# A change to a kernel

A Trainium2 kernel in raw Bass. Each change is traced through the code before it is run; then its result is given, and at the end why.

## The inputs

From the reference program:

~~~python
D_MODEL = 1024
BATCH = 1
SEQ = 1024
DEPTH = 1
CHUNK = 64
Q_BLOCK = 128
D_MIX = D_MODEL
GLA_WIDTH = D_MIX // 2
GLA_HEADS = 4
GLA_DV = GLA_WIDTH // GLA_HEADS
GLA_DK = GLA_DV // 2
GLA_LOWRANK = 16
GLA_TAU = 16.0
DIFF_WIDTH = D_MIX - GLA_WIDTH
DIFF_HEADS = 4
DIFF_DV = DIFF_WIDTH // DIFF_HEADS
DIFF_DQK = DIFF_DV // 2
ROPE_DIM = DIFF_DQK // 4
ROPE_THETA = 500000.0
MEM_LEN = 256
CROSS_HEADS = 4
CROSS_DH = D_MODEL // CROSS_HEADS
EPS = 1e-6
GLA_QK = GLA_HEADS * GLA_DK
DIFF_QK = DIFF_HEADS * 2 * DIFF_DQK
IN_SPLITS = (GLA_QK, GLA_QK, GLA_WIDTH, GLA_WIDTH, GLA_LOWRANK,
             DIFF_QK, DIFF_QK, DIFF_WIDTH, DIFF_WIDTH)
D_IN = 2 * GLA_QK + 2 * GLA_WIDTH + GLA_LOWRANK + 2 * DIFF_QK + 2 * DIFF_WIDTH
kernel_name = "hybrid_gla_diffattn_parallel_heads"
_drawn_inputs = setup_inputs
def setup_inputs(seed: int = 0) -> dict:
    key = jax.random.key(seed)
    ks = jax.random.split(key, 24)
    f32 = jnp.float32
    nrm = lambda k, shape, scale: jax.random.normal(k, shape, f32) * scale
    x = jax.random.normal(ks[0], (BATCH, SEQ, D_MODEL), f32)
    mem = jax.random.normal(ks[1], (BATCH, MEM_LEN, D_MODEL), f32)
    start = jax.random.randint(ks[2], (BATCH, 1), 0, 1024, dtype=jnp.int32)
    positions = (start + jnp.arange(SEQ, dtype=jnp.int32)[None, :]).astype(jnp.int32)
    return {
        "x": x,
        "mem": mem,
        "positions": positions,
        "norm_mix_w": 1.0 + nrm(ks[3], (DEPTH, D_MODEL), 0.02),
        "w_in": nrm(ks[4], (DEPTH, D_MODEL, D_IN), D_MODEL ** -0.5),
        "w_alpha2": nrm(ks[5], (DEPTH, GLA_LOWRANK, GLA_QK), GLA_LOWRANK ** -0.5),
        "b_alpha2": nrm(ks[6], (DEPTH, GLA_QK), 0.1),
        "gla_norm_w": 1.0 + nrm(ks[7], (DEPTH, GLA_DV), 0.02),
        "lam_q1": nrm(ks[8], (DEPTH, DIFF_DQK), 0.1),
        "lam_k1": nrm(ks[9], (DEPTH, DIFF_DQK), 0.1),
        "lam_q2": nrm(ks[10], (DEPTH, DIFF_DQK), 0.1),
        "lam_k2": nrm(ks[11], (DEPTH, DIFF_DQK), 0.1),
        "diff_norm_w": 1.0 + nrm(ks[12], (DEPTH, DIFF_DV), 0.02),
        "w_out": nrm(ks[13], (DEPTH, D_MIX, D_MODEL), D_MIX ** -0.5),
        "norm_cross_w": 1.0 + nrm(ks[14], (DEPTH, D_MODEL), 0.02),
        "norm_mem_w": 1.0 + nrm(ks[15], (DEPTH, D_MODEL), 0.02),
        "w_cq": nrm(ks[16], (DEPTH, D_MODEL, D_MODEL), D_MODEL ** -0.5),
        "w_ckv": nrm(ks[17], (DEPTH, D_MODEL, 2 * D_MODEL), D_MODEL ** -0.5),
        "w_co": nrm(ks[18], (DEPTH, D_MODEL, D_MODEL), D_MODEL ** -0.5),
        "final_norm_w": 1.0 + nrm(ks[19], (D_MODEL,), 0.02),
    }
def setup_inputs(seed=0):
    import zlib
    import numpy as np
    out = dict(_drawn_inputs(seed))
    spreads = {}
    factors = {'norm_mix_w': 3.011,
     'b_alpha2': 3.294,
     'gla_norm_w': 7.163,
     'lam_k1': 8.0,
     'lam_q2': 8.0,
     'diff_norm_w': 8.0,
     'norm_cross_w': 8.0,
     'norm_mem_w': 8.0,
     'final_norm_w': 2.838}
    for name, (base, spread) in spreads.items():
        noise = np.random.default_rng([zlib.crc32(name.encode()), seed]).standard_normal(out[name].shape)
        drawn = base * np.exp(spread * noise) if base else spread * noise
        out[name] = __import__('jax').numpy.asarray(drawn.astype(out[name].dtype))
    for name, factor in factors.items():
        out[name] = (out[name] * factor).astype(out[name].dtype)
    return out
~~~

## The kernel

This version passes the check below. Parts that the changes do not touch are left out, as marked.

~~~python
import math
from contextlib import ExitStack
import numpy as np
from concourse import mybir
F32 = mybir.dt.float32
F32R = mybir.dt.float32r
BF16 = mybir.dt.bfloat16
I32 = mybir.dt.int32
U32 = mybir.dt.uint32
ALU = mybir.AluOpType
ACT = mybir.ActivationFunctionType
AX = mybir.AxisListType
P = 128
S, D, M = 1024, 1024, 256
TT, KT, MT = S // P, D // P, M // P
EPS = 1e-6
CH = 64
GH, GDK, GDV, RANK = 4, 64, 128, 16
DH_N, DQK, DV = 4, 64, 128
XH, XD = 4, 256
ROPE, THETA = 16, 500000.0
LAM_INIT = 0.8 - 0.6 * math.exp(0.0)
NPAIR = GH // 2
NCH = S // CH
GLA_STEPS, DIFF_STEPS = NPAIR * TT, DH_N * TT
NEG = -1e30
C_GQ, C_GK, C_GV, C_GG, C_GA, C_DQ = 0, 256, 512, 1024, 1536, 1552
WC = 512
NW = 13
NRAW = 4
NSTAGE = 4
NV = 11
GROUPS = [("gqk",)] + [("gla", p) for p in range(NPAIR)] + [("diff", h) for h in range(DH_N)]
GROUPS += [("ck", 0), ("ck", 1), ("cv", 0), ("cv", 1), ("out", 0), ("out", 1)]
GROUPS += [("cq", 0), ("cq", 1), ("cq", 0), ("co", 0), ("co", 1), ("cq", 1), ("co", 0), ("co", 1)]
def group_stages():
    use = [[("G0", n, k) for n in range(2) for k in range(KT)]]
    use += [[("proj", p * TT + t) for t in range(TT)] for p in range(NPAIR)]
    use += [[("proj", GLA_STEPS + h * TT + t) for t in range(TT)] for h in range(DH_N)]
    use += [[("K", 4 * g + c) for c in range(4)] for g in range(2)]
    use += [[("V", g, m) for m in range(MT)] for g in range(2)]
    use += [[("X", g, t) for t in range(TT)] for g in range(2)]
    asked = [[[("Q", half, 2 * g + c // 2, c % 2) for c in range(4)] for g in range(2)] for half in range(2)]
    mapped = [[[("C", half, g, t) for t in range(TT // 2)] for g in range(2)] for half in range(2)]
    return use + [*asked[0], asked[1][0], *mapped[0], asked[1][1], *mapped[1]]
def stages():
    def tr(t):
        return [("tr", t, 0), ("tr", t, 1)]
    plan = [("zeros",), ("sq", 0), ("scale", 0), ("vec",), ("sq", 1), ("scale", 1), *tr(0), ("w", 0), ("sq", 2), ("scale", 2)]
# ... lines 50 to 61 left out
        if s:
            plan.append(("ovar", s - 1))
        plan.extend([("sc", s), ("kv", s)])
        if s + 1 < GLA_STEPS:
            plan.extend([("qk", s + 1), ("kdT", s + 1)])
        if s:
            plan.append(("ofin", s - 1))
        plan.extend([("proj", s + 1), ("o", s)])
    plan.extend([("ovar", GLA_STEPS - 1), ("proj", GLA_STEPS + 1), ("ofin", GLA_STEPS - 1), ("TQK", 0)])
    for i in range(DIFF_STEPS):
        if i >= 2:
            plan.append(("pvvar", i - 2))
        plan.append(("S", i))
        if i >= 2:
            plan.append(("pvfin", i - 2))
        if i + 1 < DIFF_STEPS:
            plan.append(("TQK", i + 1))
        plan.append(("comb", i))
        if i + 2 < DIFF_STEPS:
            plan.append(("proj", GLA_STEPS + i + 2))
        if i == DIFF_STEPS - 1:
            plan.append(("K", 0))
        if i:
            plan.append(("PV", i - 1))
        plan.extend(("T", i, g) for g in range(i % TT // 4 + 1))
    last = DIFF_STEPS - 1
    plan.extend([("pvvar", last - 1), ("K", 1), ("pvfin", last - 1), ("K", 2), ("PV", last), ("pvvar", last)])
    plan.extend([("pvfin", last), ("Ke", 0)])
    plan.extend([("loadm", 0), ("loadm", 1), ("K", 3), ("Ke", 1), ("Ke", 2), ("Ke", 3)])
    fill = [[("K", c), ("Ke", c)] for c in range(4, 8)] + [[("V", g, m)] for g in range(2) for m in range(MT)]
    for t in range(TT):
        plan.extend(fill[t])
        plan.extend(("MT", t, kk) for kk in range(2))
        if t + 2 < TT:
            plan.append(("loadm", t + 2))
    plan.extend(("loadx", t) for t in range(TT))
    plan.append(("loadw",))
# ... lines 99 to 104 left out
    def query(u, d):
        return ("Q", u // XH, u % XH, d)
    def split(u, d):
        return ("Qe", u // XH, u % XH, d)
    def head(kind, u):
        return (kind, u // XH, u % XH)
    def turned(u):
        return [(*head("PT", u), m) for m in range(MT)]
    def mixed_values(u):
        return [(*head("O", u), d) for d in range(2)]
    def attend(u):
        plan.extend([query(u + 1, 0), head("SC", u)] + (turned(u - 1) if u % XH else []))
        plan.extend([split(u + 1, 0), head("soft", u), query(u + 1, 1), split(u + 1, 1)])
        plan.extend(mixed_values(u - 1) if u % XH else [])
# ... lines 119 to 121 left out
    last = XH - 1
# ... lines 123 to 132 left out
    last = 2 * XH - 1
    plan.extend([head("SC", last), *turned(last - 1), head("soft", last), ("Ca", 1, 0, 0), *mixed_values(last - 1)])
    plan.extend([("Ca", 1, 0, 1), *turned(last), ("Ca", 1, 0, 2), *mixed_values(last)])
    plan.extend(("C", 1, 0, t) for t in range(4))
    for t in range(4):
        plan.extend([("C", 1, 1, t), ("fin", 4 + t)])
    return plan
def with_weights(plan):
    use = group_stages()
    place = {stage: n for n, stage in enumerate(plan)}
    def behind(stage):
        n = place[stage]
        if stage[0] == "proj":
            ends = ("o",) if stage[1] <= GLA_STEPS else ("T",)
            while n + 1 < len(plan) and not (plan[n][0] in ends and plan[n + 1][0] not in ends):
                n += 1
        elif stage[0] == "Q":
            n = place[("Qe", *stage[1:])]
        return plan[n]
    after = {}
    for g in range(2, len(use)):
        before = use[g - 1]
        early = NW - KT
        for k in range(KT):
            where = before[(k + 1) * len(before) // (early + 1)] if k < early and len(before) > 4 else (
                before[min(k // 2, len(before) - 2)] if k < early else before[-1])
            after.setdefault(behind(where), []).append(("w", g * KT + k))
    out = []
    for stage in plan:
        out.append(stage)
        out.extend(sorted(after.get(stage, [])))
    order = [stage[1] for stage in out if stage[0] == "w"]
    assert order == sorted(order)
    return out
PLAN = with_weights(stages())
SEEN = {}
NTH = {}
for _stage in PLAN:
    SEEN[_stage[0]] = SEEN.get(_stage[0], 0) + 1
    NTH[_stage] = SEEN[_stage[0]]
def at(kind, *which):
    return NTH[(kind, *which)]
def rings(kinds):
    out = {}
    for stage in PLAN:
        if stage[0] in kinds:
            out[stage] = len(out)
    return out
TR = rings({"TQK", "T", "MT", "HT", "PT"})
PJ = rings({"K", "V", "X", "Q", "O", "C"})
PJ_BANKS = (0, 2, 3, 1)
GROUP_OF = {stage: g for g, use in enumerate(group_stages()) for stage in use}
FIRST_USE = {use[0] for use in group_stages()} | {("Ca", 1, 0, 0)}
LAST_USE = {use[-1] for use in group_stages()}
SPLIT = rings({"Ke", "V", "Qe", "O"})
def late_banks():
    bank = {stage: PJ_BANKS[n % 4] for stage, n in PJ.items()}
    a, b, c, d = (PJ_BANKS[(PJ[("Q", 1, XH - 1, 0)] + n) % 4] for n in range(4))
# ... lines 191 to 194 left out
    for stage, n in zip(later, (c, d, b, a, 4)):
        bank[stage] = n
    before, held = {}, {}
    for stage in PLAN:
        if stage[0] == "Ca":
            stage = ("C", *stage[1:])
        if stage in PJ and stage not in before:
# ... lines 202 to 204 left out
LATE_BANK, LATE_BEFORE = late_banks()
def new_states(s):
    n = 2 * (s % TT) + 1
    return [n, n + 1] if n + 1 < NCH else [n]
def state_no(s, n):
    return s // TT * (NCH - 1) + n
def wait(eng, sem, value):
    if value > 0:
        eng.wait_ge(sem, value)
def build(nc, a, out):
    with ExitStack() as ctx:
        def sb(name, shape, dt=F32, stack=ctx):
            return stack.enter_context(nc.sbuf_tensor(name, shape, dt))
        def sem(name):
            return ctx.enter_context(nc.semaphore(name))
        bank0 = ctx.enter_context(nc.psum_tensor("bank0", [P, 512], F32))
        bank1 = ctx.enter_context(nc.psum_tensor("bank1", [P, 512], F32))
        wide = ctx.enter_context(nc.psum_tensor("banks2to5", [P, 4, 512], F32))
        last2 = ctx.enter_context(nc.psum_tensor("banks6to7", [P, 2, 512], F32))
# ... lines 224 to 229 left out
        ident = sb("ident", [P, P])
# ... lines 231 to 277 left out
        qkT_hi = sb("qkT_hi", [P, 2, S], F32R, part1)
        qkT_lo = sb("qkT_lo", [P, 2, S], F32R, part1)
# ... lines 280 to 333 left out
        mixed = nc.dram_tensor("mixed", (S, D), F32, kind="Internal").ap()
# ... lines 335 to 359 left out
        prep_dve = sem("gla_zeros")
        qk_act, qk_dve = sem("gla_qk_hi"), sem("gla_qk_lo")
        kd_pe, kd_act, kd_dve = sem("kendT_pe"), sem("kendT_hi"), sem("kendT_lo")
        pj_pe, pj_act, pj_dve = sem("proj_pe"), sem("proj_act"), sem("proj_dve")
        sc_pe, sc_cp, sc_act, sc_dve = sem("gla_scores_pe"), sem("gla_masked"), sem("gla_scores_hi"), sem("gla_scores_lo")
        kv_pe, st_dve, st_act, stl_dve = sem("gla_kv_pe"), sem("state_ready"), sem("state_hi"), sem("state_lo")
        o_pe, o_sum, o_act, o_dve, o_pool, of_dve = (sem(n) for n in (
            "gla_out_pe", "gla_out_summed", "gla_out_squares", "gla_out_var", "gla_out_rsqrt", "gla_out_done"))
        ring_pe, ring_act, ring_dve = sem("turned_pe"), sem("turned_hi"), sem("turned_lo")
        s_pe, s_max, s_act, s_dve = sem("scores_pe"), sem("scores_max"), sem("scores_exp"), sem("maps_combined")
        pv_pe, pv_sum, pv_act, pv_dve, pv_pool, pf_dve = (sem(n) for n in (
            "pv_pe", "pv_summed", "pv_squares", "pv_var", "pv_rsqrt", "pv_done"))
        pr_pe, pr_act, pr_dve = sem("late_proj_pe"), sem("late_proj_hi"), sem("late_proj_done")
        n_act, n_dve, n_pool = sem("res_squares"), sem("res_var"), sem("res_rsqrt")
        x_pe, x_max, x_act, x_dve = sem("cross_pe"), sem("cross_max"), sem("cross_exp"), sem("cross_probs")
        f_act, f_dve, f_pool, fo_dve = sem("fin_squares"), sem("fin_var"), sem("fin_rsqrt"), sem("fin_out")
        w_in = a["w_in"][0].rearrange("(k p) n -> k p n", p=P)
        w_of = {n: a[n][0].rearrange("(k p) n -> k p n", p=P) for n in ("w_out", "w_cq", "w_ckv", "w_co")}
        def weight_tile(n):
# ... lines 379 to 397 left out
            return w_of["w_co"][k, :, at0:at0 + WC], None
        def cols(t, n=1):
            return slice(t * P, (t + n) * P)
        def input_dest(t, kk):
            hi, lo, c = (actT_hi, actT_lo, cols(t)) if t < TT else (memT_hi, memT_lo, cols(t - TT))
            return hi[:, 4 * kk:4 * kk + 4, c], lo[:, 4 * kk:4 * kk + 4, c]
        def ring_job(stage):
            kind, *w = stage
            ps = banks[6 + TR[stage] % 2]
            if kind == "TQK":
                c = cols(w[0] % TT)
                return qkT_hi[:, :, c], qkT_lo[:, :, c], ps[:, 0:256].rearrange("p (j c) -> p j c", j=2)
            if kind == "T":
                i, g = w
                n = min(4, i % TT + 1 - 4 * g)
                ps = ps[:, 0:n * P].rearrange("p (j c) -> p j c", j=n)
                return prT_hi[:, 4 * g:4 * g + n, :], prT_lo[:, 4 * g:4 * g + n, :], ps
            if kind == "PT":
                return cpT_hi[:, w[2], :], cpT_lo[:, w[2], :], ps
            t, kk = w
            c = cols(t if kind == "MT" else t % 4)
            return (actT_hi[:, 4 * kk:4 * kk + 4, c], actT_lo[:, 4 * kk:4 * kk + 4, c],
                    ps.rearrange("p (j c) -> p j c", j=4))
        def late_job(stage):
            kind, *w = stage
            ps = banks[LATE_BANK[stage]]
            if kind == "K":
                return ck_hi[:, w[0], :], ck_lo[:, w[0], :], ps[:, 0:M], None
            if kind == "V":
                c = slice(WC * w[0], WC * w[0] + WC)
                return cv_hi[:, w[1], c], cv_lo[:, w[1], c], ps, None
            if kind == "Q":
                return cq_hi[:, w[2], :], cq_lo[:, w[2], :], ps, XD ** -0.5
            d = 2 * w[1] + w[2]
            return actT_hi[:, d, 512:1024], actT_lo[:, d, 512:1024], ps, None
        block = ctx.enter_context(nc.Block())
        @block.sync
        def _(sp):
            def load_input(t):
                src = a["x"][0, cols(t), :] if t < TT else a["mem"][0, cols(t - TT), :]
                sp.dma_start(stage_in[:, t % NSTAGE, :], src).then_inc(d_stage[t % NSTAGE], 16)
            def load_weight(n):
                if n < len(GROUPS) * KT:
                    src, _ = weight_tile(n)
                    dst = w_raw[:, n % NRAW, :]
                    if len(src.shape) == 3:
                        dst = dst.rearrange("p (j c) -> p j c", j=src.shape[1])
                    sp.dma_start(dst, src).then_inc(d_raw[n % NRAW], 16)
# ... lines 446 to 469 left out
            for stage in PLAN:
# ... lines 471 to 487 left out
                elif kind == "pvfin":
                    i = w[0]
                    h, t = divmod(i, TT)
                    sp.wait_ge(pf_dve, at("pvfin", i))
                    sp.dma_start(mixed[cols(t), GH * GDV + P * h:GH * GDV + P * h + P],
                                 mix_out[:, P * (i % 4):P * (i % 4) + P]).then_inc(d_mixd[i % 4], 16)
                elif kind == "loadm":
                    t = w[0]
                    if t == 0:
                        for j in range(2):
                            sp.wait_ge(d_mixg[j], 16 * GLA_STEPS // 2)
                        for j in range(4):
                            sp.wait_ge(d_mixd[j], 16 * DIFF_STEPS // 4)
                    else:
                        if t >= 2:
                            sp.wait_ge(ring_pe, TR[("MT", t - 2, 1)] + 1)
                    sp.dma_start((tile_a, tile_b)[t % 2][:, :], mixed[cols(t), :]).then_inc(d_tile[t % 2], 16)
                elif kind == "loadx":
                    if w[0] == 0:
                        sp.wait_ge(pr_pe, PJ[("V", 1, MT - 1)] + 1)
                    sp.dma_start(x_res[:, w[0], :], a["x"][0, cols(w[0]), :]).then_inc(d_xres[w[0]], 16)
                elif kind == "loadw":
                    sp.wait_ge(ring_pe, TR[("MT", TT - 1, 1)] + 1)
                    sp.dma_start(tile_b[:, :], a["final_norm_w"].partition_broadcast(P)).then_inc(d_fw, 16)
                elif kind == "fin":
# ... lines 513 to 527 left out
            def rsqrt(dst, src, n, sem_in, value, sem_out):
                pool.wait_ge(sem_in, value)
                pool.tensor_tensor(dst, src, neg_half[:, 0:n], ALU.pow).then_inc(sem_out, 1)
# ... lines 531 to 548 left out
        def _(act):
            steps = [0]
            def then_wait(ins):
                steps[0] += 1
                ins.then_inc(act_step, 1)
                act.wait_ge(act_step, steps[0])
            squared = []
            def square(src, total, sem_done, value):
                if squared:
                    act.wait_ge(*squared.pop())
                n = src.shape[-1]
                act.activation(junk[:, 0:n], src, ACT.Square, accum_out=total).then_inc(sem_done, 1)
                squared.append((sem_done, value))
            def copy(dst, src, scale=1.0):
                return act.activation(dst, src, ACT.Copy, scale=scale)
            for stage in PLAN:
# ... lines 565 to 573 left out
                elif kind == "tr":
                    hi, _ = input_dest(*w)
                    act.wait_ge(tr_pe, at(*stage))
                    ps = banks[w[1]].rearrange("p (j c) -> p j c", j=4)
                    copy(hi, ps).then_inc(tr_act, 1)
                elif kind == "w":
                    n = w[0]
                    act.wait_ge(d_raw[n % NRAW], 16 * (n // NRAW + 1))
                    wait(act, w_used, n - NW + 1)
                    if n == 0:
                        act.wait_ge(vec_dve, 1)
# ... lines 585 to 587 left out
                    copy(w_hi[:, n % NW, :], w_raw[:, n % NRAW, :],
                         1.0 if scale is None else scale).then_inc(w_act, 1)
                elif kind == "gate":
                    n = w[0]
# ... lines 592 to 609 left out
                elif kind == "qk":
# ... lines 611 to 618 left out
                    copy(q_hi[:, s % 2, 0:4:3, :], q_dec[:, p, cols(t)].rearrange("p (j c) -> p j c", j=2))
                    copy(k_hi[:, s % 2, :], k_inv[:, p, cols(t)]).then_inc(qk_act, 1)
                elif kind == "kdT":
                    s = w[0]
                    act.wait_ge(kd_pe, s + 1)
                    if s >= 2:
                        act.wait_ge(kv_pe, at("kv", s - 2))
                    copy(ke_hi[:, s % 2, :], bank1[:, 0:P]).then_inc(kd_act, 1)
                elif kind == "proj" and w[0] < GLA_STEPS:
                    s = w[0]
# ... lines 629 to 635 left out
                elif kind == "sc":
                    s = w[0]
                    act.wait_ge(sc_cp, s + 1)
                    if s:
                        act.wait_ge(o_pe, at("o", s - 1))
                    copy(sc_hi[:, :, :], sc_f[:, :, :]).then_inc(sc_act, 1)
                elif kind == "kv":
                    s = w[0]
                    for n in new_states(s):
                        act.wait_ge(st_dve, state_no(s, n))
                        if s >= 2:
                            act.wait_ge(o_pe, at("o", s - 2))
                        copy(st2[:, n % 4, 0, :], state[:, n % 2, :]).then_inc(st_act, 1)
                elif kind == "o":
                    s = w[0]
                    act.wait_ge(o_sum, s + 1)
                    for hh in range(2):
                        square(o_f[:, s % 2, hh, :], sq_o[:, s % 2, hh:hh + 1], o_act, 2 * s + hh + 1)
                elif kind == "proj":
                    s = w[0]
                    i = s - GLA_STEPS
                    act.wait_ge(pj_pe, s + 1)
                    if i >= 2:
                        act.wait_ge(ring_pe, TR[("TQK", i - 2)] + 1)
                    copy(qk_tok[:, i % 2, :, ROPE:DQK],
                         bank0[:, 0:256].rearrange("p (j c) -> p j c", j=4)[:, :, ROPE:DQK])
                    wait(act, pv_pe, i - NV + TT)
                    copy(dv2[:, i % NV, 0, :], bank0[:, 256:384])
                    act.wait_ge(pj_dve, s)
                    act.activation(tanh_g[:, 0:P], bank0[:, 384:512], ACT.Tanh, scale=0.5).then_inc(pj_act, 1)
                elif kind in ("TQK", "T", "MT", "HT", "PT"):
                    act.wait_ge(ring_pe, TR[stage] + 1)
                    if stage == ("TQK", 0):
                        act.wait_ge(qk_dve, GLA_STEPS)
                        act.wait_ge(kd_pe, GLA_STEPS)
                    elif kind == "TQK":
                        act.wait_ge(s_pe, w[0])
                    elif stage == ("T", 0, 0):
                        act.wait_ge(of_dve, GLA_STEPS)
                    elif kind == "T":
                        act.wait_ge(pv_pe, w[0])
                    elif kind == "MT":
                        act.wait_ge(pj_pe, GLA_STEPS + DIFF_STEPS)
                    elif kind == "HT":
                        act.wait_ge(pr_pe, PJ[("X", 1, w[0])] + 1 if w[0] < 4 else PJ[("Q", 0, 3, 1)] + 1)
                    elif w[1] or w[0]:
                        prev = ("O", w[0], w[1] - 1, 1) if w[1] else ("O", 0, XH - 1, 1)
                        act.wait_ge(pr_pe, PJ[prev] + 1)
                    hi, _, ps = ring_job(stage)
                    copy(hi, ps).then_inc(ring_act, 1)
                elif kind == "S":
                    i = w[0]
                    n = P * (i % TT + 1)
                    act.wait_ge(s_max, i + 1)
                    if i:
                        act.wait_ge(ring_pe, TR[("T", i - 1, (i - 1) % TT // 4)] + 1)
                    for m in range(2):
                        last = act.activation(
                            prob[:, m, 0:n], wide[:, 2 * m:2 * m + 2, :].rearrange("p j c -> p (j c)")[:, 0:n],
                            ACT.Exp, scale=DQK ** -0.5, bias=neg_maxs[:, i % 2, m:m + 1],
                            accum_out=exp_sum[:, i % 2, m:m + 1])
                    last.then_inc(s_act, 1)
                elif kind == "PV":
                    i = w[0]
                    act.wait_ge(pv_sum, i + 1)
                    square(pv_f[:, i % 2, :], sq_o[:, i % 2, 0:1], pv_act, i + 1)
                elif kind in ("Ke", "V", "Qe", "O"):
                    job = (kind[0], *w) if kind in ("Ke", "Qe") else stage
                    act.wait_ge(pr_pe, PJ[job] + 1)
                    if stage == ("Ke", 0):
                        act.wait_ge(pf_dve, DIFF_STEPS)
                    if stage == ("O", 0, 0, 0):
                        act.wait_ge(pr_pe, PJ[("X", 1, TT - 1)] + 1)
# ... lines 709 to 713 left out
                    hi, _, ps, scale = late_job(job)
                    copy(hi, ps, 1.0 if scale is None else scale).then_inc(pr_act, 1)
                elif kind == "nsq":
                    t = w[0]
# ... lines 718 to 720 left out
                elif kind == "soft":
                    u = at("soft", *w)
                    act.wait_ge(x_max, u)
                    if u > 1:
                        act.wait_ge(ring_pe, TR[("PT", *divmod(u - 2, XH), 1)] + 1)
                    else:
                        act.wait_ge(ring_pe, TR[("MT", TT - 2, 1)] + 1)
                    for j in range(4):
                        t = 4 * w[0] + j
# ... lines 730 to 739 left out
        def _(dve):
            steps = [0]
            def then_wait(ins):
                steps[0] += 1
                ins.then_inc(dve_step, 1)
                dve.wait_ge(dve_step, steps[0])
            def lo_part(dst, src, hi, scale=None):
                if scale is None:
                    return dve.tensor_tensor(dst, src, hi.bitcast(F32), ALU.subtract)
                return dve.scalar_tensor_tensor(dst, src, scale, hi.bitcast(F32), ALU.mult, ALU.subtract)
            for stage in PLAN:
# ... lines 751 to 766 left out
                elif kind == "const":
# ... lines 768 to 771 left out
                    then_wait(dve.tensor_copy(ga_hi, ga_raw[:, :, :]))
                    lo_part(ga_lo, ga_raw[:, :, :], ga_hi).then_inc(dve_c, 1)
                elif kind == "ang":
                    dve.wait_ge(d_lam, 16 * 4)
# ... lines 776 to 834 left out
                elif kind == "gsum":
# ... lines 836 to 844 left out
                    G = g_l[:, :, :].rearrange("p a (j c) -> p (a j) c", c=CH)
# ... lines 846 to 877 left out
                elif kind == "qk":
# ... lines 879 to 881 left out
                    lo_part(q_lo[:, s % 2, 0:4:3, :], q_dec[:, p, cols(t)].rearrange("p (j c) -> p j c", j=2),
                            q_hi[:, s % 2, 0:4:3, :])
                    lo_part(k_lo[:, s % 2, :], k_inv[:, p, cols(t)], k_hi[:, s % 2, :]).then_inc(qk_dve, 1)
                elif kind == "kdT":
                    s = w[0]
                    dve.wait_ge(kd_act, s + 1)
                    lo_part(ke_lo[:, s % 2, :], bank1[:, 0:P], ke_hi[:, s % 2, :]).then_inc(kd_dve, 1)
                elif kind == "proj" and w[0] < GLA_STEPS:
                    s = w[0]
                    dve.wait_ge(pj_act, s + 1)
                    lo_part(v2[:, s % 2, 1, :], bank0[:, 0:256], v2[:, s % 2, 0, :])
                    wait(dve, of_dve, s - 1)
                    dve.scalar_tensor_tensor(gate[:, 256 * (s % 2):256 * (s % 2) + 256], tanh_g[:, :], 1.0,
                                             bank0[:, 256:512], ALU.add, ALU.mult).then_inc(pj_dve, 1)
                elif kind == "sc":
# ... lines 897 to 902 left out
                    dve.wait_ge(sc_act, s + 1)
                    lo_part(sc_lo[:, :, :], sc_f[:, :, :], sc_hi[:, :, :]).then_inc(sc_dve, 1)
                elif kind == "kv":
                    s = w[0]
                    p, t = divmod(s, TT)
                    dve.wait_ge(kv_pe, s + 1)
                    for n in new_states(s):
                        kv = banks[4 + (n - 1) % 2][:, 0:256]
                        no = state_no(s, n)
                        wait(dve, st_dve, no - 1 if n > 1 else 0)
                        if n == 1:
                            dve.tensor_copy(state[:, 1, :], kv).then_inc(st_dve, 1)
# ... lines 915 to 918 left out
                    for n in new_states(s):
                        dve.wait_ge(st_act, state_no(s, n))
                        lo_part(st2[:, n % 4, 1, :], state[:, n % 2, :], st2[:, n % 4, 0, :]).then_inc(stl_dve, 1)
                elif kind == "o":
                    s = w[0]
                    dve.wait_ge(o_pe, at("o", s))
                    halves = last2[:, :, 0:2 * P].rearrange("p h (a c) -> p h c a", a=2)
                    dve.tensor_reduce(o_f[:, s % 2, :, :], halves, AX.X, ALU.add).then_inc(o_sum, 1)
                elif kind == "ovar":
                    s = w[0]
# ... lines 929 to 942 left out
                elif kind == "proj":
# ... lines 944 to 949 left out
                    lo_part(dv2[:, i % NV, 1, :], bank0[:, 256:384], dv2[:, i % NV, 0, :])
                    dve.wait_ge(of_dve, GLA_STEPS - (i < 2))
                    wait(dve, pf_dve, i - 3)
                    dve.scalar_tensor_tensor(gate[:, P * (i % 4):P * (i % 4) + P], tanh_g[:, 0:P], 1.0,
                                             bank0[:, 384:512], ALU.add, ALU.mult)
                    ps = bank0[:, 0:256].rearrange("p (j c) -> p j c", j=4)
                    rot = qk_tok[:, i % 2, :, 0:ROPE]
                    h = ROPE // 2
                    cs, sn = (x[:, t, :].unsqueeze(1).to_broadcast([P, 4, ROPE]) for x in (rope_c, rope_s))
                    if i >= 2:
                        dve.wait_ge(ring_pe, TR[("TQK", i - 2)] + 1)
                    dve.tensor_tensor(rot_s[:, :, 0:h], ps[:, :, h:ROPE], sn[:, :, 0:h], ALU.mult)
                    dve.tensor_tensor(rot_s[:, :, h:ROPE], ps[:, :, 0:h], sn[:, :, h:ROPE], ALU.mult)
                    then_wait(dve.tensor_tensor(rot_c[:, :, :], ps[:, :, 0:ROPE], cs, ALU.mult))
                    dve.tensor_tensor(rot, rot_c[:, :, :], rot_s[:, :, :], ALU.add).then_inc(pj_dve, 1)
                elif kind in ("TQK", "T", "MT", "HT", "PT"):
                    hi, lo, ps = ring_job(stage)
                    dve.wait_ge(ring_act, TR[stage] + 1)
                    lo_part(lo, ps, hi).then_inc(ring_dve, 1)
                elif kind == "S":
                    i = w[0]
                    n = P * (i % TT + 1)
                    dve.wait_ge(s_pe, i + 1)
                    both = wide[:, :, :].rearrange("p (m j) c -> p m (j c)", m=2)[:, :, 0:n]
                    then_wait(dve.tensor_reduce(neg_max[:, i % 2, :], both, AX.X, ALU.max, negate=True))
# ... lines 975 to 988 left out
                elif kind == "PV":
                    i = w[0]
                    dve.wait_ge(pv_pe, i + 1)
                    halves = bank1[:, 0:2 * P].rearrange("p (a c) -> p c a", a=2)
                    dve.tensor_reduce(pv_f[:, i % 2, :], halves, AX.X, ALU.add).then_inc(pv_sum, 1)
                elif kind == "pvvar":
                    i = w[0]
# ... lines 996 to 999 left out
                elif kind == "pvfin":
                    i = w[0]
                    dve.wait_ge(pv_pool, i + 1)
                    if i < 4:
                        dve.wait_ge(d_mixg[i // 2], 16 * GLA_STEPS // 2)
                    else:
                        dve.wait_ge(d_mixd[i % 4], 16 * (i // 4))
# ... lines 1007 to 1009 left out
                elif kind in ("Ke", "V", "Qe", "O"):
                    job = (kind[0], *w) if kind in ("Ke", "Qe") else stage
                    hi, lo, ps, scale = late_job(job)
                    dve.wait_ge(pr_act, SPLIT[stage] + 1)
                    lo_part(lo, ps, hi, scale).then_inc(pr_dve, 1)
                elif kind in ("X", "C"):
                    g, t = w[-2], w[-1] + (4 * w[0] if kind == "C" else 0)
# ... lines 1017 to 1050 left out
        def _(pe):
            def mm3(dst, l_hi, l_lo, r_hi, r_lo, start, stop):
                pe.matmul(dst, l_hi, r_hi, start=start, stop=False)
                pe.matmul(dst, l_hi, r_lo, start=False, stop=False)
                return pe.matmul(dst, l_lo, r_hi, start=False, stop=stop)
            def project(stage, dst, stationary, moving, first=0, end=KT):
                g = GROUP_OF[("C", *stage[1:]) if stage[0] == "Ca" else stage]
                for k in range(first, end):
# ... lines 1059 to 1068 left out
            def signal(ins, stage, sem_done):
                if stage in LAST_USE:
                    pe.wait_ge(w_used, (GROUP_OF[stage] + 1) * KT)
                    pe.nop().then_inc(sem_done, 1)
                else:
                    ins.then_inc(sem_done, 1)
            def weights(c, n=P):
                return lambda k, slot: (w_hi[:, slot, c:c + n], w_lo[:, slot, c:c + n])
            def activations(c):
                return lambda k, slot: (actT_hi[:, k, c], actT_lo[:, k, c])
            def memory_tokens(c):
                return lambda k, slot: (memT_hi[:, k, c], memT_lo[:, k, c])
            def late_bank(stage):
                if LATE_BEFORE[stage] is not None:
                    pe.wait_ge(pr_dve, PJ[LATE_BEFORE[stage]] + 1)
                return banks[LATE_BANK[stage]]
            def turn(stage, parts):
                wait(pe, ring_dve, TR[stage] - 1)
                ps = banks[6 + TR[stage] % 2]
                for j, src in enumerate(parts):
                    last = pe.transpose(ps[:, cols(j)], src, ident[:, :])
                last.then_inc(ring_pe, 1)
            for stage in PLAN:
# ... lines 1092 to 1122 left out
                elif kind == "G0":
# ... lines 1124 to 1129 left out
                    for c in range(4):
                        if k == 0:
                            wait(pe, g0_dve, 4 * n + c - 3)
                        last = mm3(banks[4 + c], w_hi[:, k, cols(c)], w_lo[:, k, cols(c)],
                                   actT_hi[:, k, t], actT_lo[:, k, t], k == 0, k == KT - 1)
# ... lines 1135 to 1138 left out
                    if n == 1 and k == KT - 1:
                        pe.wait_ge(w_used, KT)
                        pe.nop().then_inc(g0_pe, 1)
                elif kind == "kdT":
                    s = w[0]
                    p, t = divmod(s, TT)
                    if s == 0:
                        pe.wait_ge(g0_dve, 8)
                    wait(pe, kd_dve, s)
                    pe.transpose(bank1[:, 0:P], k_end[:, p, cols(t)], ident[:, :]).then_inc(kd_pe, 1)
                elif kind == "proj":
                    s = w[0]
                    wait(pe, pj_dve, s)
                    if s == 0:
                        pe.wait_ge(tr_dve, at("tr", TT + 1, 1))
# ... lines 1154 to 1156 left out
                elif kind == "sc":
                    s = w[0]
                    pe.wait_ge(qk_dve, s + 1)
                    wait(pe, sc_cp, s)
                    if s == 0:
                        pe.wait_ge(z_act, 2)
# ... lines 1163 to 1170 left out
                elif kind == "kv":
                    s = w[0]
                    j = s % 2
                    pe.wait_ge(kd_dve, s + 1)
                    pe.wait_ge(pj_dve, s + 1)
                    wait(pe, st_dve, state_no(s - 1, new_states(s - 1)[-1]) if s else 0)
                    if s == 0:
                        pe.wait_ge(g0_dve, 8)
# ... lines 1179 to 1185 left out
                elif kind == "o":
# ... lines 1187 to 1190 left out
                    pe.wait_ge(stl_dve, state_no(s, 2 * t + 1))
                    wait(pe, o_sum, s)
                    if s == 0:
                        pe.wait_ge(g0_dve, 8)
# ... lines 1195 to 1208 left out
                            for hh in range(2):
                                rows = slice(GDK * hh, GDK * hh + GDK)
                                last = pe.matmul(banks[6 + hh][:, 0:P],
                                                 q_lo[rows, j, q2, :].rearrange("p a c -> p (a c)"),
                                                 st2[rows, n % 4, 0, cols(hh)], start=False, stop=c == 1)
                    last.then_inc(o_pe, 1)
                elif kind == "TQK":
                    i = w[0]
                    pe.wait_ge(pj_dve, GLA_STEPS + i + 1)
                    if i == 0:
                        pe.wait_ge(o_sum, GLA_STEPS)
                    tok = qk_tok[:, i % 2, :, :].rearrange("p (j m) c -> p j (m c)", j=2)
                    turn(stage, [tok[:, 0, :], tok[:, 1, :]])
                elif kind == "S":
                    i = w[0]
                    t = i % TT
                    n = P * (t + 1)
                    pe.wait_ge(ring_dve, TR[("TQK", i)] + 1)
                    wait(pe, s_act, i)
                    if i == 0:
                        pe.wait_ge(dve_c, 1)
                        pe.wait_ge(st_dve, state_no(GLA_STEPS - 1, NCH - 1))
                    for g in range(0, n, 512):
                        keys = slice(g, min(g + 512, n))
                        parts = ((qkT_hi, qkT_hi), (qkT_hi, qkT_lo), (qkT_lo, qkT_hi))
                        for m, (l, r) in enumerate(parts):
                            for half in range(2):
# ... lines 1236 to 1239 left out
                            if m == 0 and keys.stop == n:
                                for half in range(2):
                                    rows = slice(DQK * half, DQK * half + DQK)
                                    c = (n - CH) % 512
                                    pe.matmul(wide[:, 2 * half + g // 512, c:c + CH], row_pick[rows, :],
                                              row_neg[rows, :], start=False, stop=False)
                    last.then_inc(s_pe, 1)
                elif kind == "T":
                    i, g = w
                    pe.wait_ge(s_dve, i + 1)
                    turn(stage, [prob[:, 0, cols(b)] for b in range(4 * g, min(4 * g + 4, i % TT + 1))])
                elif kind == "PV":
                    i = w[0]
                    t = i % TT
                    pe.wait_ge(ring_dve, TR[("T", i, t // 4)] + 1)
                    wait(pe, pv_sum, i)
                    if i == 0:
                        pe.wait_ge(kd_dve, GLA_STEPS)
                    for b in range(t + 1):
                        v = (i - t + b) % NV
                        pe.matmul(bank1[:, 0:256], prT_hi[:, b, :], dv2[:, v, :, :].rearrange("p a c -> p (a c)"),
                                  start=b == 0, stop=False)
                        last = pe.matmul(bank1[:, 0:P], prT_lo[:, b, :], dv2[:, v, 0, :], start=False, stop=b == t)
                    last.then_inc(pv_pe, 1)
                elif kind == "K":
                    ps = late_bank(stage)
                    if w[0] == 0:
                        pe.wait_ge(pj_dve, GLA_STEPS + DIFF_STEPS)
                    if w[0] == 1:
                        pe.wait_ge(s_act, DIFF_STEPS)
                    if w[0] == 3:
                        pe.wait_ge(pv_sum, DIFF_STEPS)
                    last = project(stage, ps[:, 0:M], weights(P * (w[0] % 4)), memory_tokens(slice(0, M)))
                    signal(last, stage, pr_pe)
# ... lines 1274 to 1281 left out
                elif kind == "X":
                    g, t = w
                    if g == 0:
                        pe.wait_ge(ring_dve, TR[("MT", t, 1)] + 1)
                    last = project(stage, late_bank(stage), activations(cols(t)),
                                   lambda k, slot: (w_hi[:, slot, :], w_lo[:, slot, :]))
# ... lines 1288 to 1292 left out
                elif kind == "Q":
                    half, h, d = w
                    pe.wait_ge(ring_dve, TR[("HT", 4 * half + 3, 1)] + 1)
                    last = project(stage, late_bank(stage), weights(P * (2 * (h % 2) + d)),
                                   activations(slice(0, 512)))
                    signal(last, stage, pr_pe)
                elif kind == "SC":
                    half, h = w
                    pe.wait_ge(pr_dve, PJ[("Q", half, h, 1)] + 1)
                    wait(pe, x_act, at(*stage) - 1)
                    for t in range(4):
                        for d in range(2):
# ... lines 1305 to 1312 left out
                elif kind == "O":
                    half, h, d = w
                    pe.wait_ge(ring_dve, TR[("PT", half, h, 1)] + 1)
                    ps = late_bank(stage)
                    c = slice(XD * h + P * d, XD * h + P * d + P)
# ... lines 1318 to 1324 left out
                    def outputs(k, slot):
                        if kind == "Ca" and k == 0:
                            pe.wait_ge(pr_dve, PJ[("O", half, 1, 1)] + 1)
                        if kind == "C" and k % 2 == 0:
                            pe.wait_ge(pr_dve, PJ[("O", half, k // 2, 1)] + 1)
                        return actT_hi[:, k, 512 + P * t:640 + P * t], actT_lo[:, k, 512 + P * t:640 + P * t]
# ... lines 1331 to 1337 left out
NAMES = ["x", "mem", "positions", "norm_mix_w", "w_in", "w_alpha2", "b_alpha2", "gla_norm_w", "lam_q1", "lam_k1",
         "lam_q2", "lam_k2", "diff_norm_w", "w_out", "norm_cross_w", "norm_mem_w", "w_cq", "w_ckv", "w_co",
         "final_norm_w"]
def kernel(**inputs):
# ... lines 1342 to 1345 left out
    for name in NAMES:
        array = np.ascontiguousarray(inputs[name])
        arrays[f"in_{name}"] = array
        args[name] = nc.dram_tensor(f"in_{name}", array.shape, mybir.dt.from_np(array.dtype),
                                    kind="ExternalInput").ap()
    out = nc.dram_tensor("out", (1, S, D), F32, kind="ExternalOutput").ap()
# ... lines 1352 to 1355 left out
~~~

## The check

Each version is built for the chip and then run in the instruction-level simulator with its race detector on. The run must end, and the outputs must be finite and agree with the reference within bounds. A version can fail by a data race, a semaphore race, a deadlock, NaN or inf, wrong values, a read of memory that it has not written, or a refusal by the build. The simulator fills memory that was never written with NaN and refuses most reads of bytes that still belong to an earlier tile.

## Change 1, to the kernel above

~~~diff
--- before.py
+++ after.py
@@ -68,25 +68,25 @@
             plan.append(("ofin", s - 1))
         plan.extend([("proj", s + 1), ("o", s)])
     plan.extend([("ovar", GLA_STEPS - 1), ("proj", GLA_STEPS + 1), ("ofin", GLA_STEPS - 1), ("TQK", 0)])
-    for i in range(DIFF_STEPS):
-        if i >= 2:
-            plan.append(("pvvar", i - 2))
-        plan.append(("S", i))
-        if i >= 2:
-            plan.append(("pvfin", i - 2))
-        if i + 1 < DIFF_STEPS:
-            plan.append(("TQK", i + 1))
-        plan.append(("comb", i))
+    def turned_maps(i):
+        return [("T", i, g) for g in range(i % TT // 4 + 1)]
+    last = DIFF_STEPS - 1
+    plan.extend([("S", 0), ("E", 0), ("comb", 0), ("TQK", 1), ("proj", GLA_STEPS + 2)])
+    for i in range(last):
+        plan.append(("S", i + 1))
+        plan.extend([("pvvar", i - 1)] if i else [])
+        plan.extend(turned_maps(i))
+        plan.extend([("pvfin", i - 1)] if i else [])
+        plan.extend([("E", i + 1), ("comb", i + 1)])
         if i + 2 < DIFF_STEPS:
-            plan.append(("proj", GLA_STEPS + i + 2))
-        if i == DIFF_STEPS - 1:
+            plan.append(("TQK", i + 2))
+        if i + 3 < DIFF_STEPS:
+            plan.append(("proj", GLA_STEPS + i + 3))
+        if i == last - 2:
             plan.append(("K", 0))
-        if i:
-            plan.append(("PV", i - 1))
-        plan.extend(("T", i, g) for g in range(i % TT // 4 + 1))
-    last = DIFF_STEPS - 1
-    plan.extend([("pvvar", last - 1), ("K", 1), ("pvfin", last - 1), ("K", 2), ("PV", last), ("pvvar", last)])
-    plan.extend([("pvfin", last), ("Ke", 0)])
+        plan.append(("PV", i))
+    plan.extend([("K", 1), ("pvvar", last - 1), *turned_maps(last), ("pvfin", last - 1), ("K", 2), ("PV", last)])
+    plan.extend([("pvvar", last), ("pvfin", last), ("Ke", 0)])
     plan.extend([("loadm", 0), ("loadm", 1), ("K", 3), ("Ke", 1), ("Ke", 2), ("Ke", 3)])
     fill = [[("K", c), ("Ke", c)] for c in range(4, 8)] + [[("V", g, m)] for g in range(2) for m in range(MT)]
     for t in range(TT):
@@ -142,8 +142,11 @@
     place = {stage: n for n, stage in enumerate(plan)}
     def behind(stage):
         n = place[stage]
-        if stage[0] == "proj":
-            ends = ("o",) if stage[1] <= GLA_STEPS else ("T",)
+        if stage[0] == "proj" and stage[1] > GLA_STEPS:
+            while plan[n][0] != "TQK":
+                n += 1
+        elif stage[0] == "proj":
+            ends = ("o",)
             while n + 1 < len(plan) and not (plan[n][0] in ends and plan[n + 1][0] not in ends):
                 n += 1
         elif stage[0] == "Q":
@@ -156,6 +159,11 @@
         for k in range(KT):
             where = before[(k + 1) * len(before) // (early + 1)] if k < early and len(before) > 4 else (
                 before[min(k // 2, len(before) - 2)] if k < early else before[-1])
+            if k >= early and where[0] == "proj" and where[1] > GLA_STEPS:
+                i = where[1] - GLA_STEPS - 3
+                where = ("PV", i) if k == early else ("T", i + 1, (i + 1) % TT // 4)
+                after.setdefault(where, []).append(("w", g * KT + k))
+                continue
             after.setdefault(behind(where), []).append(("w", g * KT + k))
     out = []
     for stage in plan:
@@ -178,7 +186,7 @@
         if stage[0] in kinds:
             out[stage] = len(out)
     return out
-TR = rings({"TQK", "T", "MT", "HT", "PT"})
+TR = rings({"T", "MT", "HT", "PT"})
 PJ = rings({"K", "V", "X", "Q", "O", "C"})
 PJ_BANKS = (0, 2, 3, 1)
 GROUP_OF = {stage: g for g, use in enumerate(group_stages()) for stage in use}
@@ -366,6 +374,7 @@
         o_pe, o_sum, o_act, o_dve, o_pool, of_dve = (sem(n) for n in (
             "gla_out_pe", "gla_out_summed", "gla_out_squares", "gla_out_var", "gla_out_rsqrt", "gla_out_done"))
         ring_pe, ring_act, ring_dve = sem("turned_pe"), sem("turned_hi"), sem("turned_lo")
+        tq_pe, tq_act, tq_dve = sem("diff_qkT_pe"), sem("diff_qkT_hi"), sem("diff_qkT_lo")
         s_pe, s_max, s_act, s_dve = sem("scores_pe"), sem("scores_max"), sem("scores_exp"), sem("maps_combined")
         pv_pe, pv_sum, pv_act, pv_dve, pv_pool, pf_dve = (sem(n) for n in (
             "pv_pe", "pv_summed", "pv_squares", "pv_var", "pv_rsqrt", "pv_done"))
@@ -404,9 +413,6 @@
         def ring_job(stage):
             kind, *w = stage
             ps = banks[6 + TR[stage] % 2]
-            if kind == "TQK":
-                c = cols(w[0] % TT)
-                return qkT_hi[:, :, c], qkT_lo[:, :, c], ps[:, 0:256].rearrange("p (j c) -> p j c", j=2)
             if kind == "T":
                 i, g = w
                 n = min(4, i % TT + 1 - 4 * g)
@@ -418,6 +424,9 @@
             c = cols(t if kind == "MT" else t % 4)
             return (actT_hi[:, 4 * kk:4 * kk + 4, c], actT_lo[:, 4 * kk:4 * kk + 4, c],
                     ps.rearrange("p (j c) -> p j c", j=4))
+        def query_keys(i):
+            c = cols(i % TT)
+            return qkT_hi[:, :, c], qkT_lo[:, :, c], bank1[:, 256:512].rearrange("p (j c) -> p j c", j=2)
         def late_job(stage):
             kind, *w = stage
             ps = banks[LATE_BANK[stage]]
@@ -655,22 +664,25 @@
                     s = w[0]
                     i = s - GLA_STEPS
                     act.wait_ge(pj_pe, s + 1)
-                    if i >= 2:
-                        act.wait_ge(ring_pe, TR[("TQK", i - 2)] + 1)
+                    wait(act, tq_pe, i - 1)
                     copy(qk_tok[:, i % 2, :, ROPE:DQK],
                          bank0[:, 0:256].rearrange("p (j c) -> p j c", j=4)[:, :, ROPE:DQK])
                     wait(act, pv_pe, i - NV + TT)
                     copy(dv2[:, i % NV, 0, :], bank0[:, 256:384])
                     act.wait_ge(pj_dve, s)
                     act.activation(tanh_g[:, 0:P], bank0[:, 384:512], ACT.Tanh, scale=0.5).then_inc(pj_act, 1)
-                elif kind in ("TQK", "T", "MT", "HT", "PT"):
-                    act.wait_ge(ring_pe, TR[stage] + 1)
-                    if stage == ("TQK", 0):
+                elif kind == "TQK":
+                    i = w[0]
+                    act.wait_ge(tq_pe, i + 1)
+                    if i == 0:
                         act.wait_ge(qk_dve, GLA_STEPS)
                         act.wait_ge(kd_pe, GLA_STEPS)
-                    elif kind == "TQK":
-                        act.wait_ge(s_pe, w[0])
-                    elif stage == ("T", 0, 0):
+                    wait(act, s_pe, i)
+                    hi, _, ps = query_keys(i)
+                    copy(hi, ps).then_inc(tq_act, 1)
+                elif kind in ("T", "MT", "HT", "PT"):
+                    act.wait_ge(ring_pe, TR[stage] + 1)
+                    if stage == ("T", 0, 0):
                         act.wait_ge(of_dve, GLA_STEPS)
                     elif kind == "T":
                         act.wait_ge(pv_pe, w[0])
@@ -683,7 +695,7 @@
                         act.wait_ge(pr_pe, PJ[prev] + 1)
                     hi, _, ps = ring_job(stage)
                     copy(hi, ps).then_inc(ring_act, 1)
-                elif kind == "S":
+                elif kind == "E":
                     i = w[0]
                     n = P * (i % TT + 1)
                     act.wait_ge(s_max, i + 1)
@@ -956,13 +968,16 @@
                     rot = qk_tok[:, i % 2, :, 0:ROPE]
                     h = ROPE // 2
                     cs, sn = (x[:, t, :].unsqueeze(1).to_broadcast([P, 4, ROPE]) for x in (rope_c, rope_s))
-                    if i >= 2:
-                        dve.wait_ge(ring_pe, TR[("TQK", i - 2)] + 1)
+                    wait(dve, tq_pe, i - 1)
                     dve.tensor_tensor(rot_s[:, :, 0:h], ps[:, :, h:ROPE], sn[:, :, 0:h], ALU.mult)
                     dve.tensor_tensor(rot_s[:, :, h:ROPE], ps[:, :, 0:h], sn[:, :, h:ROPE], ALU.mult)
                     then_wait(dve.tensor_tensor(rot_c[:, :, :], ps[:, :, 0:ROPE], cs, ALU.mult))
                     dve.tensor_tensor(rot, rot_c[:, :, :], rot_s[:, :, :], ALU.add).then_inc(pj_dve, 1)
-                elif kind in ("TQK", "T", "MT", "HT", "PT"):
+                elif kind == "TQK":
+                    hi, lo, ps = query_keys(w[0])
+                    dve.wait_ge(tq_act, w[0] + 1)
+                    lo_part(lo, ps, hi).then_inc(tq_dve, 1)
+                elif kind in ("T", "MT", "HT", "PT"):
                     hi, lo, ps = ring_job(stage)
                     dve.wait_ge(ring_act, TR[stage] + 1)
                     lo_part(lo, ps, hi).then_inc(ring_dve, 1)
@@ -1215,15 +1230,18 @@
                 elif kind == "TQK":
                     i = w[0]
                     pe.wait_ge(pj_dve, GLA_STEPS + i + 1)
+                    wait(pe, tq_dve, i)
                     if i == 0:
-                        pe.wait_ge(o_sum, GLA_STEPS)
+                        pe.wait_ge(kd_dve, GLA_STEPS)
                     tok = qk_tok[:, i % 2, :, :].rearrange("p (j m) c -> p j (m c)", j=2)
-                    turn(stage, [tok[:, 0, :], tok[:, 1, :]])
+                    for j in range(2):
+                        last = pe.transpose(bank1[:, 256 + P * j:384 + P * j], tok[:, j, :], ident[:, :])
+                    last.then_inc(tq_pe, 1)
                 elif kind == "S":
                     i = w[0]
                     t = i % TT
                     n = P * (t + 1)
-                    pe.wait_ge(ring_dve, TR[("TQK", i)] + 1)
+                    pe.wait_ge(tq_dve, i + 1)
                     wait(pe, s_act, i)
                     if i == 0:
                         pe.wait_ge(dve_c, 1)
@@ -1247,6 +1265,8 @@
                 elif kind == "T":
                     i, g = w
                     pe.wait_ge(s_dve, i + 1)
+                    if i == 0:
+                        pe.wait_ge(o_sum, GLA_STEPS)
                     turn(stage, [prob[:, 0, cols(b)] for b in range(4 * g, min(4 * g + 4, i % TT + 1))])
                 elif kind == "PV":
                     i = w[0]
~~~

### Trace

1. The hunks in order.
- `stages()`: S(i+1) moves ahead of T(i). A new stage `E` is split off S. TQK runs two ahead, proj three ahead, and K(0) is placed at i = last-2 = 29.
- `with_weights`: diff-group weights go behind the next TQK. For k ≥ 5 they go behind PV(i) or T(i+1).
- `TR`: TQK leaves the ring on banks 6 and 7.
- New semaphores `tq_pe`, `tq_act`, `tq_dve`.
- `ring_job` loses TQK, and `query_keys` puts it in `bank1[:, 256:512]`.
- ACT: proj waits on `tq_pe`, TQK gets its own branch, and the exponentials run under `E`.
- DVE: proj waits on `tq_pe`, and TQK gets its own branch.
- PE: TQK writes bank 1 and waits on `tq_dve` and `kd_dve`. S waits on `tq_dve`. T waits on `o_sum` at i = 0.

2. Plan by hand. Head: TQK0, S0, E0, comb0, TQK1, proj18. Trip i=0: S1, T(0,0), E1, comb1, TQK2, proj19, PV0. Trip i=5: S6, pvvar4, T(5,0), T(5,1), pvfin4, E6, comb6, TQK7, proj24, PV5. Trip 29: S30, ..., TQK31, K0, PV29. Trip 30: S31, ..., E31, comb31, PV30. Then K1, pvvar30, T31, pvfin30, K2, PV31. Every stage of 0..31 appears once.

3. Can the weight stages deadlock or get out of order? `early` = 13-8 = 5. For diff head h the k<5 weights follow `before[1,2,4,5,6]`, each moved to the next TQK; the last, after proj 8h+6 (trip 8h+3), lands on TQK(8h+6) in trip 8h+4. For k ≥ 5, i = 8h+7-3 = 8h+4: weight 5 follows PV(8h+4), and weights 6 and 7 follow T(8h+5, 1). This order ascends, so the assertion holds. Weight 5 overwrites slab 0 of the running group; its last user, proj 8h+7, is issued on PE in trip 8h+4 before PV. The next group's first proj is in trip 8h+5, after T(8h+5,1). For h=3 the consumer is K0 in trip 29, after T(29,1). No cycle appears here.

4. Score ordering. S(i+1) waits `wait(pe, s_act, i)` with its own index, so E(i) has left banks 2 to 5. E waits `s_max`, so it follows the maximum. `prob` is rewritten by E(i+1) after `ring_pe` reaches T(i)'s last block, already issued in that trip. T(i) itself waited for `s_dve` at i+1, so comb(i) has also read its half. Closed.

5. `qk_tok` and `qkT`. ACT proj i' waits `tq_pe` ≥ i'-1, which means TQK(i'-2) is done, the last reader of slot i'%2. DVE waits the same count. ACT TQK(i+2) waits `s_pe` ≥ i+2, so S(i+1) has read the key columns; DVE's low part follows through `tq_act`. No stale or unwritten read shows.

6. `dv2` and `gate`. Proj i' reuses slot i'-11, whose last reader is at latest PV(i'-4); the wait is `pv_pe` ≥ i'-3, and PV(i'-4) lies one trip earlier. `wait(dve, pf_dve, i - 3)` means pvfin(i'-4), placed earlier in the same trip. Both waits can be met and both cover the slot.

7. Ring change. T(0,0) is now entry 0 on bank 6; `o_sum` ≥ 16 frees banks 6 and 7. Later entries wait `ring_dve`, two behind. K1 waits `s_act` 32 and K3 waits `pv_sum` 32. S31 already waited `tq_dve` 32, so bank 1 is clear of TQK for K3.

8. Bank 1 is now shared: TQK uses columns 256:512 and PV columns 0:256. For GLA, TQK0 waits `kd_dve` 16, which ends the kdT use. TQK against TQK is ordered by `wait(pe, tq_dve, i)`. The remaining question is TQK against PV.

9. Trip i: PE issues TQK(i+2), then proj(i+3), then PV(i). ACT reads columns 256:512 with `copy(hi, ps)` and DVE reads them with `lo_part(lo, ps, hi)`. PV(i) waits only `ring_dve` for T(i), `pv_sum` ≥ i and, at i = 0, `kd_dve` 16. In DVE's order T(i)'s low part comes before TQK(i+2), and the sum of PV(i-1) belongs to the trip before. Proj(i+3) waits `pj_dve` ≥ 16+i+3, which is proj(i+2), also before DVE's TQK(i+2). The wait that would cover the readers, `tq_dve` ≥ i+3, comes with S(i+2), after PV(i). Lines 1154 to 1156 and the middle of `project` are left out; weights change only per group, so they would hardly order every trip, but this is not seen.

10. So PE may write bank 1 while ACT or DVE reads it. In trip 5 DVE has the maximum over S6, T(5), comb6 and then TQK7's low part, while PE needs only T(5), TQK7 and proj24. In trip 29 the projection between them is K0, whose `pj_dve` ≥ 48 also belongs to an earlier trip. The bytes are disjoint, but the Trainium skill's PSUM page counts two engines on one bank × quadrant at once as a collision, disjoint columns included, with wrong data for the reader. PV's first matmul also has `start=b == 0`, which that page says clears the written-bits over the whole 2 KiB bank, the TQK columns included; the data stay.

11. The opposite side: TQK(i+2) writes bank 1 while DVE may still reduce PV(i-1) from columns 0:256. Its waits are `pj_dve` for proj(i+2) and `tq_dve` for TQK(i+1), both earlier on DVE than PV(i-1). S(i+1) waits ACT's E(i), and T(i) waits comb(i), both before PV(i-1) too. So this pair is unordered as well. In the old code kdT and PV, both on bank 1, waited for their readers (`kd_dve`, `pv_sum`).

12. Weighing. No cycle, wrong slot or unwritten read was found, and columns do not overlap byte by byte. The fault met first is the unordered sharing of bank 1 between PV or TQK on PE and the reads on ACT and DVE, in every trip from the first. A detector that goes by bank reports it. One that goes by bytes, or only by actual overlap, could let the kernel through, since proj often gives the readers time. The forecast is a data race by PSUM bank conflict, with real doubt about the detector's grain.

Verdict before the run: it fails with a data race (chance of passing: 40 in 100).

### Result

The version failed with a data race.

~~~text
PsumBankConflict: PSUM bank conflict (core 0): PE WRITE(bank1) and the earlier Activation READ(bank1) both use PSUM bank 1, partitions 0-31, and nothing orders them: the earlier instruction is Activation instruction #256 and engine PE is only synchronized with Activation instructions through #253.
Prior Instruction I-1328 : ACT Activation wait:S[scores_pe]>=2 out=[dt.float32r@qkT_hi_set+256:[[2048, 128], [1024, 2], [1, 128]]] in=[dt.float32@bank1_set+256:[[512, 128], [1, 256]], 0, 1, 0] func=ActivationFunctionType.Copy  update:S[diff_qkT_hi]++1
Current Instruction I-6691 :  PE Matmult wait:S[kendT_lo]>=16 out=[dt.float32@bank1_set:[[512, 128], [1, 256]]] in=[dt.float32r@dv2_set:[[2816, 128], [1, 256]], dt.float32r@prT_hi_set:[[1024, 128], [1, 128]]] start_tensor_calc=True stop_tensor_calc=False tile_size=(128, 128) tile_position=(0, 0) 
~~~

## Trying a fix

Steps 9 and 11 found it. `scores_pe`>=2 marks ACT's copy of `("TQK", 2)`; `kendT_lo`>=16 marks PE's `("PV", 0)`, both on bank 1. The `bank1[:, 256:512]` line set it off. PV must wait for TQK's low part, and TQK for the preceding PV sum.

~~~diff
--- before.py
+++ after.py
@@ -1232,4 +1232,5 @@
                     pe.wait_ge(pj_dve, GLA_STEPS + i + 1)
                     wait(pe, tq_dve, i)
+                    wait(pe, pv_sum, i - 2)
                     if i == 0:
                         pe.wait_ge(kd_dve, GLA_STEPS)
@@ -1274,4 +1275,5 @@
                     pe.wait_ge(ring_dve, TR[("T", i, t // 4)] + 1)
                     wait(pe, pv_sum, i)
+                    wait(pe, tq_dve, min(i + 3, DIFF_STEPS))
                     if i == 0:
                         pe.wait_ge(kd_dve, GLA_STEPS)
~~~

PV(i) follows TQK(i+2), so `tq_dve` i+3, capped at 32, covers both readers; TQK(i+2) needs `pv_sum` i for PV(i-1). The awaited DVE work depends only on PE stages already issued: S(i+1), T(i) and TQK(i+2) for the first wait, PV(i-1) for the second. That leaves no visible cycle, and the uncounted increments come after each wait. K3 already waits `pv_sum` 32. The remaining risk is a hidden later fault around left-out lines or the moved K stages. Chance of passing: 87 in 100.

The patched version passed the check.

The run confirms that both added waits together pass the check with no deadlock; neither was tested alone, and the patched version was not run on a chip. The patch cures both sides of the sharing and gives up the overlap of each PE write with the other stage's readers. The forecast's "depends only on PE stages already issued: S(i+1), T(i) and TQK(i+2)" is incomplete: `pvvar` and `pvfin` of i-1, earlier on DVE, also need PV(i-1), and DVE's part of proj(i+2), earlier still, needs that projection. PE has issued both by then.

## Why change 1 failed

By the Trainium skill's PSUM page, a TensorE write overlapping a ScalarE or VectorE read on one bank × quadrant raises an error and mostly gives the reader wrong data, disjoint columns included. A chip run that overlaps them would be harmed (not run). Before the change TQK wrote banks 6 and 7 under `ring_dve`, so in the differential part PV alone used bank 1 until K3, under `pv_sum`.

The trace in hindsight. The forecast was right. Steps 9 and 10 decided it: PV(i) lacks `tq_dve` >= i+3, and the columns share a bank.

One step overstates. Step 12 says the sharing is unordered "in every trip from the first". Trip 30 issues no TQK, and S31 has already waited `tq_dve` 32, so PV(30) is ordered; the PV side covers trips 0 to 29. The TQK side of step 11 covers trips 1 to 29, since no PV comes before trip 0 and no TQK comes after trip 29.

The result settles step 12's doubt about the detector's grain: it reports disjoint columns. Step 9 left `project` unseen; the message confirms that nothing there orders trip 0. Step 11's second fault was not reported; the patched version closes it with the `pv_sum` wait, which no run tested alone.

To carry over. When a change moves an operation's output into another operation's PSUM bank, check that each PE write to that bank is ordered, by its own wait or through an earlier one, against every ACT and DVE access of the other operation's data in the same quadrants, disjoint columns included.
